# A change to a kernel

A Trainium2 kernel in raw Bass. Each change is traced through the code before it is run; then its result is given, and at the end why.

## The inputs

From the reference program:

~~~python
D_MODEL = 2048
BATCH = 1
SEQ = 256
DEPTH = 2
GRID_W = 64
N_MIXERS = 2
N_SSM_LAYERS = (DEPTH + N_MIXERS - 1) // N_MIXERS
N_NA_LAYERS = DEPTH // N_MIXERS
EXPAND = 2
SSM_D_INNER = EXPAND * D_MODEL
SSM_HEAD_DIM = 64
SSM_HEADS = SSM_D_INNER // SSM_HEAD_DIM
SSM_GROUPS = 8
SSM_STATE = 128
SSM_CONV_W = 7
SSM_CHUNK = 128
SSM_CONV_DIM = SSM_D_INNER + 2 * SSM_GROUPS * SSM_STATE
SSM_IN_DIM = SSM_D_INNER + SSM_CONV_DIM + 2 * SSM_HEADS
NA_D_INNER = EXPAND * D_MODEL
NA_HEAD_DIM = 128
NA_HEADS = NA_D_INNER // NA_HEAD_DIM
NA_WIN_H = 8
NA_WIN_W = 16
NA_IN_DIM = 4 * NA_D_INNER
NORM_EPS = 1e-5
DT_MIN = 1e-3
DT_MAX = 1e-1
kernel_name = "bidir_ssd_natten_hybrid"
_drawn_inputs = setup_inputs
def setup_inputs(seed: int = 0) -> dict:
    key = jax.random.key(seed)
    ks = jax.random.split(key, 16)
    f32 = jnp.float32
    NS, NN = N_SSM_LAYERS, N_NA_LAYERS
    x = jax.random.normal(ks[0], (BATCH, SEQ, D_MODEL), f32)
    norm_w = 1.0 + 0.02 * jax.random.normal(ks[1], (DEPTH, D_MODEL), f32)
    ssm_w_in = jax.random.normal(ks[2], (NS, D_MODEL, SSM_IN_DIM), f32) * D_MODEL ** -0.5
    ssm_conv_w = jax.random.normal(ks[3], (NS, SSM_CONV_W, SSM_CONV_DIM), f32) * SSM_CONV_W ** -0.5
    ssm_conv_b = 0.02 * jax.random.normal(ks[4], (NS, SSM_CONV_DIM), f32)
    dt0 = jnp.exp(jax.random.uniform(ks[5], (NS, 2, SSM_HEADS), f32,
                                     np.log(DT_MIN), np.log(DT_MAX)))
    ssm_dt_bias = dt0 + jnp.log(-jnp.expm1(-dt0))
    ssm_A_log = jnp.log(jax.random.uniform(ks[6], (NS, 2, SSM_HEADS), f32, 1.0, 16.0))
    ssm_D = 1.0 + 0.1 * jax.random.normal(ks[7], (NS, SSM_HEADS), f32)
    ssm_norm_w = 1.0 + 0.02 * jax.random.normal(ks[8], (NS, SSM_D_INNER), f32)
    ssm_w_out = jax.random.normal(ks[9], (NS, SSM_D_INNER, D_MODEL), f32) * SSM_D_INNER ** -0.5
    na_w_in = jax.random.normal(ks[10], (NN, D_MODEL, NA_IN_DIM), f32) * D_MODEL ** -0.5
    na_rpb = 0.1 * jax.random.normal(ks[11], (NN, NA_HEADS, 2 * NA_WIN_H - 1, 2 * NA_WIN_W - 1), f32)
    na_w_out = jax.random.normal(ks[12], (NN, NA_D_INNER, D_MODEL), f32) * NA_D_INNER ** -0.5
    final_norm_w = 1.0 + 0.02 * jax.random.normal(ks[13], (D_MODEL,), f32)
    return {"x": x, "norm_w": norm_w, "ssm_w_in": ssm_w_in, "ssm_conv_w": ssm_conv_w,
            "ssm_conv_b": ssm_conv_b, "ssm_dt_bias": ssm_dt_bias, "ssm_A_log": ssm_A_log,
            "ssm_D": ssm_D, "ssm_norm_w": ssm_norm_w, "ssm_w_out": ssm_w_out,
            "na_w_in": na_w_in, "na_rpb": na_rpb, "na_w_out": na_w_out,
            "final_norm_w": final_norm_w}
def setup_inputs(seed=0):
    import zlib
    import numpy as np
    out = dict(_drawn_inputs(seed))
    spreads = {}
    factors = {}
    for name, (base, spread) in spreads.items():
        noise = np.random.default_rng([zlib.crc32(name.encode()), seed]).standard_normal(out[name].shape)
        drawn = base * np.exp(spread * noise) if base else spread * noise
        out[name] = __import__('jax').numpy.asarray(drawn.astype(out[name].dtype))
    for name, factor in factors.items():
        out[name] = (out[name] * factor).astype(out[name].dtype)
    return out
~~~

## The kernel

This version passes the check below. Parts that the changes do not touch are left out, as marked.

~~~python
from contextlib import ExitStack
import concourse.bass as bass
from concourse import mybir
F32 = mybir.dt.float32
F32R = mybir.dt.float32r
ACT = mybir.ActivationFunctionType
ALU = mybir.AluOpType
P = 128
SEQ = 256
NT = SEQ // P
DM = 2048
DI = 4096
KM, KI = DM // P, DI // P
GROUPS = 8
GH = 8
HP = 64
TAPS = 7
NB = 512
GRID_W = 64
GRID_H = SEQ // GRID_W
HD = 128
AH = 4
EPS = 1e-5
COL_Z, COL_X, COL_B, COL_C, COL_DT = 0, DI, 2 * DI, 2 * DI + 1024, 2 * DI + 2048
SLAB = 1024
RING = 4
DT_SLABS = 2
SSM, OUT, NA, FIN = 20, 16, 32, 16
# ... lines 29 to 32 left out
A_HI, A_LO, DT, XOFF_SC, Y_SC, SKIP, NPAR = 0, 4, 8, 12, 14, 16, 17
LE, GE, GT, LT = range(4)
def wait(eng, sem, value):
    if isinstance(value, int) and value <= 0:
        return
    eng.wait_ge(sem, value)
def bidir_hybrid(nc, x, norm_w, final_w, ssm_w_in, conv_wb, dt_bias, a_log, ssm_d, ssm_nw, ssm_w_out,
                 na_w_in, rpb_rows, na_w_out, c_ident, c_tri, c_win, out):
    with ExitStack() as ctx:
        def sb(name, shape, dt=F32):
            return ctx.enter_context(nc.sbuf_tensor(name, shape, dt))
        def sem(name):
            return ctx.enter_context(nc.semaphore(name))
# ... lines 46 to 60 left out
        cur = sb("cur", [P, NPAR, GH])
# ... lines 62 to 66 left out
        rawx = front[:, 512:1536].rearrange("p (t n) -> p t n", t=NT)
        cacc = front[:, 1536:3072].rearrange("p (c n) -> p c n", c=6)
        ctanh = front[:, 3072:4096].rearrange("p (c n) -> p c n", c=4)
        work = sb("work", [P, 9984])
        va = sb("va", [P, 4, NB], F32R)
        def area(at, n, parts=NT):
            return work[:, at:at + n].rearrange("p (t n) -> p t n", t=parts)
        xs, xdtf, xdtb, xoff = (area(1024 * i, 1024) for i in range(4))
        ztanh = xdtf
        gz, yb = area(4096, 1024), area(5120, 1024)
        toff, ebuf = work[:, 6144:6656], work[:, 6656:7168]
        mf, mb = area(7168, 1024), area(8192, 1024)
        cbf, cbb, cbo = area(9216, 256), area(9472, 256), area(9728, 256)
        qs, ks, qT, kT, vt, agz = (area(1024 * i, 1024) for i in range(6))
        atanh = qs
        bias, sc, pT = area(6144, 1024), area(7168, 1024), work[:, 8192:8704]
        hcur, junk = area(8704, 1024), work[:, 7168:7680]
        fw = work[:, 0:DM]
# ... lines 85 to 89 left out
        SS, MS, RSTD, RHALF = 0, 2, 4, 6
        YSS, YCUR, YR = 8, 10, 12
        HSS, HCUR, HQ = 14, 16, 18
        MX, NMX, DEN, RDEN = 24, 28, 32, 40
        def st(c, n=1):
            return stat[:, c:c + n]
        bank = [ctx.enter_context(nc.psum_tensor(f"bank{i}", [P, NB], F32)) for i in range(8)]
        TR, XP, YA = bank[5], bank[6], bank[7]
# ... lines 98 to 100 left out
        xt0_ready, u_hi_ready, u_lo_ready = sem("xt0_ready"), sem("u_hi_ready"), sem("u_lo_ready")
# ... lines 102 to 105 left out
        cw_ready, cw_staged, par_staged = sem("cw_ready"), sem("cw_staged"), sem("par_staged")
        bc_evac, x_evac, z_evac = sem("bc_evac"), sem("x_evac"), sem("z_evac")
        bct_ready, xt_ready, xback_ready = sem("bct_ready"), sem("xt_ready"), sem("xback_ready")
        conv_init, conv_tap, ctanh_ready, conv_out = (
            sem(n) for n in ("conv_init", "conv_tap", "ctanh_ready", "conv_out"))
        cb_done, cb_evac, gz_ready, xs_evac = sem("cb_done"), sem("cb_evac"), sem("gz_ready"), sem("xs_evac")
        va_ready, xp_done, e_ready, m_ready = sem("va_ready"), sem("xp_done"), sem("e_ready"), sem("m_ready")
        xdt_ready, xoff_ready, skip_ready = sem("xdt_ready"), sem("xoff_ready"), sem("skip_ready")
        yoff_done, toff_ready, ypart_ready, ydiag_done = (
            sem(n) for n in ("yoff_done", "toff_ready", "ypart_ready", "ydiag_done"))
        ysum_ready, y_ready, ysq_ready, yss_ready = (
            sem(n) for n in ("ysum_ready", "y_ready", "ysq_ready", "yss_ready"))
        yt_ready, yt_hi_ready, yt_lo_ready = sem("yt_ready"), sem("yt_hi_ready"), sem("yt_lo_ready")
        yr_ready, x_again, o_first, o_evac, h_kept, hsq_ready, hss_ready, ht_ready, ht_hi, ht_lo = (
# ... lines 120 to 131 left out
        def slot(j):
            return (DT_SLABS + j) % RING
        def loads(phase, it, j):
            first = 1 if slot(j) < DT_SLABS else 0
            if phase == SSM0:
                return first + 6 * it + 2 + j // RING
            if phase == OUT0:
                return first + 6 * GROUPS + 4 * it + j // RING + 1
            if phase == NA0:
                return first + 6 * GROUPS + 16 + 8 * it + j // RING + 1
            return first + 6 * GROUPS + 16 + 8 * GROUPS + 4 * it + j // RING + 1
        def count(phase, it, j):
            per = {SSM0: SSM, OUT0: OUT, NA0: NA, FIN0: FIN}[phase]
            return phase + per * it + j + 1
        def act_slab(n, s, loaded):
            nc.scalar.wait_ge(raw_full[s], 16 * loaded)
            if not isinstance(n, int) or n > RING:
                nc.scalar.wait_ge(slab_used, n - RING)
            nc.scalar.activation(w_hi[:, s, :], raw[:, s, :], ACT.Copy).then_inc(hi_ready, 1)
        def dve_slab(n, s):
            nc.vector.wait_ge(hi_ready, n)
            nc.vector.tensor_tensor(w_lo[:, s, :], raw[:, s, :], w_hi[:, s, :].bitcast(F32),
                                    ALU.subtract).then_inc(lo_ready, 1)
        def pe_slab(n, s, act_hi, act_lo, kt0, kts, width, outs, first, last, shared=False, tile_free=None,
                    first_done=None):
            pe = nc.tensor
            pe.wait_ge(lo_ready, n)
            for t in range(NT):
                if tile_free is not None:
                    wait(pe, tile_free[0], tile_free[1] + t)
                for k in range(kts):
                    col = slice(k * width, (k + 1) * width)
                    a_h = act_hi[:, kt0 + k, t * P:(t + 1) * P]
                    a_l = act_lo[:, kt0 + k, t * P:(t + 1) * P]
                    opens = first and k == 0 and not (shared and t == 1)
                    closes = last and k == kts - 1
                    pe.matmul(outs[t], a_h, w_hi[:, s, col], start=opens, stop=False, skip_group_check=True)
                    pe.matmul(outs[t], a_h, w_lo[:, s, col], start=False, stop=False, skip_group_check=True)
                    mm = pe.matmul(outs[t], a_l, w_hi[:, s, col], start=False, stop=closes,
                                   skip_group_check=True)
                if t == 0 and first_done is not None:
                    mm.then_inc(first_done, 1)
            mm.then_inc(slab_used, 1)
# ... lines 175 to 182 left out
        def _(sp):
            def free(n):
                if not isinstance(n, int) or n > RING:
                    sp.wait_ge(lo_ready, n - RING)
            def load(n, s, src, k0, kts, cols, waits_for=1):
                if waits_for:
                    free(n + waits_for - 1)
                sp.dma_start(raw[:, s, :].rearrange("p (k n) -> p k n", k=kts),
                             src[:, k0:k0 + kts, cols]).then_inc(raw_full[s], 16)
# ... lines 192 to 214 left out
            def na_slabs(it, prev):
                for j in range(NA):
                    load(count(NA0, it, j), slot(j), w3, 2 * (j % 8), 2,
                         bass.ds(it * NB + (j // 8) * DI, NB))
                    if j in (28, 31):
                        load_bias(it, (j - 28) // 3)
                    if j in (2, 5) and prev is not None:
                        load_bias(prev, 2 + (j - 2) // 3)
# ... lines 223 to 238 left out
            for j in range(OUT):
                load(count(OUT0, 0, j), slot(j), w2, 2 * j, 2, slice(0, NB))
                if j == 10:
                    sp.wait_ge(xback_ready, 2 * GROUPS)
                    for t in range(NT):
                        sp.dma_start(h[:, t, :], x_v[:, t, :]).then_inc(x_again, 16)
# ... lines 245 to 267 left out
        def _(pe):
            def transpose(dst, src):
                return pe.transpose(dst, src, ident[:, :])
            def ssm_slab(it, j):
# ... lines 272 to 281 left out
                elif j < 12:
                    if j == 4:
                        wait(pe, x_evac, it)
                    pe_slab(n, s, uT_hi, uT_lo, 2 * (j - 4), 2, NB, [bank[1][:, :], bank[2][:, :]],
                            j == 4, j == 11)
                else:
                    if j == 12:
                        wait(pe, z_evac, it)
                    pe_slab(n, s, uT_hi, uT_lo, 2 * (j - 12), 2, NB, [bank[3][:, :], bank[4][:, :]],
                            j == 12, j == 19)
            def x_turn(q, r):
                for i in range(2):
                    for t in range(NT):
                        c = 2 * r + i
                        m = transpose(TR[:, i * SEQ + t * P:i * SEQ + (t + 1) * P], rawx[:, t, c * P:(c + 1) * P])
                m.then_inc(xt_ready, 1)
            def exponents(q, b):
                pe.wait_ge(va_ready, q * 4 + b + 1)
                if b > 0:
                    pe.wait_ge(e_ready, q * 4 + b)
                for i in range(4):
                    m = pe.matmul(XP[:, :], tri[:, GT if i < 2 else LT, :], va[:, i, :], start=(i == 0), stop=(i == 3))
                m.then_inc(xp_done, 1)
            def y_off(q, t):
                pe.wait_ge(xoff_ready, q * 2 + NT)
                if t == 0:
                    pe.wait_ge(xs_evac, q * 2 + 2)
                else:
                    pe.wait_ge(ysum_ready, q * 2 + 1)
                pe.matmul(YA[:, :], cbo[:, 1 - t, :], xoff[:, 1 - t, :], start=True, stop=True).then_inc(yoff_done, 1)
            def y_diag(q, t):
                pe.wait_ge(m_ready, q * 4 + 2 * t + 2)
                pe.wait_ge(xdt_ready, q * 2 + t + 1)
                pe.wait_ge(toff_ready, q * 2 + t + 1)
                for b in range(2):
                    for i in range(4):
                        cols = slice((4 * b + i) * HP, (4 * b + i + 1) * HP)
                        pe.matmul(YA[:, cols], mf[:, b, i * P:(i + 1) * P], xdtf[:, t, cols], start=True, stop=False)
                        m = pe.matmul(YA[:, cols], mb[:, b, i * P:(i + 1) * P], xdtb[:, t, cols], start=False, stop=True)
                    m.then_inc(ydiag_done, 1)
            def ssm_step(j, q):
                if j == 5:
                    pe.wait_ge(bc_evac, q + 1)
                    wait(pe, xs_evac, q * 2)
                    for c in range(2):
                        for t in range(NT):
                            m = transpose(TR[:, c * SEQ + t * P:c * SEQ + (t + 1) * P], rawbc[:, t, c * P:(c + 1) * P])
                    m.then_inc(bct_ready, 1)
                if j == 10:
                    pe.wait_ge(conv_out, q * 3 + 1)
                    for t in range(NT):
                        m = pe.matmul(TR[:, t * SEQ:(t + 1) * SEQ], cacc[:, 0, t * P:(t + 1) * P], cacc[:, 1, :],
                                      start=True, stop=True)
                    m.then_inc(cb_done, 1)
                if j == 13:
                    pe.wait_ge(x_evac, q + 1)
                    pe.wait_ge(cb_evac, q + 1)
                    x_turn(q, 0)
                if j == 17:
                    pe.wait_ge(conv_tap, q * 36 + 24)
                    x_turn(q, 1)
                if j == 15:
                    wait(pe, yt_lo_ready, q * 4)
                    exponents(q, 0)
                if j == 19:
                    exponents(q, 1)
                if j == 21:
                    pe.wait_ge(conv_out, q * 3 + 3)
                    for t in range(NT):
                        for c in range(4):
                            m = transpose((TR, YA)[t][:, c * P:(c + 1) * P], cacc[:, 2 + c, t * P:(t + 1) * P])
                        m.then_inc(xback_ready, 1)
                if j == 23:
                    y_off(q, 0)
                if j == 24:
                    exponents(q, 2)
                if j == 25:
                    y_diag(q, 0)
                if j == 26:
                    exponents(q, 3)
                if j == 27:
                    y_off(q, 1)
                if j == 29:
                    y_diag(q, 1)
                if j == 31:
                    pe.wait_ge(y_ready, q * 2 + 2)
                    pe.wait_ge(e_ready, q * 4 + 4)
                    for c in range(4):
                        for t in range(NT):
                            at = (c % 2) * SEQ + t * P
                            m = transpose((YA, XP)[c // 2][:, at:at + P], yb[:, t, c * P:(c + 1) * P])
                        if c % 2:
                            m.then_inc(yt_ready, 1)
            def out_slab(nb, j):
# ... lines 376 to 381 left out
                if isinstance(nb, int):
                    pe.wait_ge(yt_lo_ready, 2 * j + 2)
                pe_slab(count(OUT0, nb, j), slot(j), yT_hi, yT_lo, 2 * j, 2, NB, [bank[1][:, :], bank[2][:, :]],
                        j == 0, j == OUT - 1, tile_free=free, first_done=o_first if j == OUT - 1 else None)
            def out_step(j, nb):
                if j == 17:
                    pe.wait_ge(o_evac, nb * 2 + 2)
                    for c in range(4):
                        for t in range(NT):
                            at = (c % 2) * SEQ + t * P
                            m = transpose((TR, XP)[c // 2][:, at:at + P], hcur[:, t, c * P:(c + 1) * P])
                        if c % 2:
                            m.then_inc(ht_ready, 1)
            def na_slab(it, j):
                b = j // 8
                if j % 8 == 0:
                    first = isinstance(it, int)
                    if b == 0:
                        pe.wait_ge(o_evac, 8) if first else pe.wait_ge(v_evac, it)
                    if b == 1:
                        pe.wait_ge(z_evac, GROUPS) if first else pe.wait_ge(g_evac, it)
                    if b == 2:
                        pe.wait_ge(q_evac, it + 1)
# ... lines 405 to 410 left out
            def head_turn(src, banks, done):
                for i in range(AH):
                    for t in range(NT):
                        at = (i % 2) * SEQ + t * P
                        m = transpose(banks[i // 2][:, at:at + P], src[:, t, i * HD:(i + 1) * HD])
                    if i % 2:
                        m.then_inc(done, 1)
            def na_step(j, q):
                if j == 20:
                    pe.wait_ge(q_evac, q + 1)
                    wait(pe, ot_lo, q * 4)
                    head_turn(qs, (bank[0], TR), qt_ready)
                if j == 22:
# ... lines 424 to 475 left out
                for t in range(NT):
                    at = (c % 2) * SEQ + t * P
                    m = transpose(bank[c // 2][:, at:at + P], h[:, t, c * P:(c + 1) * P])
                if c % 2:
                    m.then_inc(xt0_ready, 1)
            for j in range(DT_SLABS):
                pe.wait_ge(u_lo_ready, KM)
                pe_slab(j + 1, j, uT_hi, uT_lo, 8 * j, 8, P, [bank[0][:, t * P:(t + 1) * P] for t in range(NT)],
                        j == 0, j == 1, shared=True)
            for j in range(SSM):
                ssm_slab(0, j)
                if j == 1:
                    pe.wait_ge(ap_ready, 2)
# ... lines 489 to 522 left out
        def _(act):
            def root():
                return nc.scalar.activation(st(MS, 2), st(MS, 2), ACT.Sqrt)
            def conv_start(q, banks, first, which):
                for i in range(2):
                    m = nc.scalar.activation(cacc[:, first + i, :], banks[:, i * SEQ:(i + 1) * SEQ], ACT.Identity,
                                             scale=cwc[:, first + i, 3:4], bias=cwc[:, first + i, TAPS:TAPS + 1])
                m.then_inc(conv_init, 1)
            def conv_tanh(q, first, at, which):
                act.wait_ge(conv_tap, q * 36 + 12 * (which + 1))
                if which != 1:
                    wait(act, conv_out, q * 3 + which)
                nc.scalar.activation(ctanh[:, at:at + 2, :], cacc[:, first:first + 2, :], ACT.Tanh
                                     ).then_inc(ctanh_ready, 1)
            def ssm_step(j, q):
                if j == 7:
                    act.wait_ge(slab_used, count(SSM0, q, 3))
                    for t in range(NT):
                        m = nc.scalar.activation(rawbc[:, t, :], bank[0][:, t * 2 * P:(t + 1) * 2 * P], ACT.Copy,
                                                 scale=st(RSTD + t))
                    m.then_inc(bc_evac, 1)
                if j == 9:
                    act.wait_ge(bct_ready, q + 1)
                    act.wait_ge(cw_staged, q + 1)
                    conv_start(q, TR, 0, 0)
                if j == 11:
                    conv_tanh(q, 0, 0, 0)
                if j == 15:
                    act.wait_ge(slab_used, count(SSM0, q, 11))
                    for t in range(NT):
                        m = nc.scalar.activation(rawx[:, t, :], bank[1 + t][:, :], ACT.Copy, scale=st(RSTD + t))
                    m.then_inc(x_evac, 1)
                if j == 17:
                    act.wait_ge(xt_ready, q * 2 + 1)
                    wait(act, xback_ready, q * 2)
                    conv_start(q, TR, 2, 1)
                if j == 19:
                    conv_tanh(q, 2, 2, 1)
                    exp_x(q, 0)
                if j == 20:
                    act.wait_ge(xt_ready, q * 2 + 2)
                    conv_start(q, TR, 4, 2)
                if j == 22:
                    conv_tanh(q, 4, 0, 2)
                if j == 23:
                    exp_x(q, 1)
                    act.wait_ge(slab_used, count(SSM0, q, 19))
                    for t in range(NT):
                        nc.scalar.activation(gz[:, t, :], bank[3 + t][:, :], ACT.Copy, scale=st(RHALF + t))
                        m = nc.scalar.activation(ztanh[:, t, :], bank[3 + t][:, :], ACT.Tanh, scale=st(RHALF + t))
                    m.then_inc(z_evac, 1)
                if j == 24:
                    for t in range(NT):
                        act.wait_ge(xback_ready, q * 2 + t + 1)
                        nc.scalar.activation(xs[:, t, :], (TR, YA)[t][:, :], ACT.Copy).then_inc(xs_evac, 1)
                if j == 27:
                    exp_x(q, 2)
                if j == 29:
                    exp_x(q, 3)
                if j == 34:
                    for t in range(NT):
                        act.wait_ge(y_ready, q * 2 + t + 1)
                        act.wait_ge(m_ready, q * 4 + 4)
                        if t:
                            act.wait_ge(ysq_ready, q * 2 + t)
                        nc.scalar.activation(ebuf, yb[:, t, :], ACT.Square, accum_out=st(YCUR + t)
                                             ).then_inc(ysq_ready, 1)
                    for c in range(4):
                        act.wait_ge(yt_ready, q * 2 + c // 2 + 1)
                        nc.scalar.activation(yT_hi[:, bass.ds(q * 4 + c, 1), :], (YA, XP)[c // 2][:, (c % 2) * SEQ:
                                             (c % 2 + 1) * SEQ].unsqueeze(1), ACT.Copy,
                                             scale=snw[:, bass.ds(q * 4 + c, 1)]).then_inc(yt_hi_ready, 1)
            def exp_x(q, b):
                act.wait_ge(xp_done, q * 4 + b + 1)
                if b == 0:
                    wait(act, ysq_ready, q * 2)
                wait(act, m_ready, q * 4 + b)
                nc.scalar.activation(ebuf, XP[:, :], ACT.Exp).then_inc(e_ready, 1)
            def out_step(j, nb):
                if j == 19:
# ... lines 603 to 615 left out
            def rows_out(dst, q, j_last, pair, scale, done):
                act.wait_ge(slab_used, count(NA0, q, j_last))
                for t in range(NT):
                    m = nc.scalar.activation(dst[:, t, :], bank[pair + t][:, :], ACT.Copy, scale=st(scale + t))
                m.then_inc(done, 1)
            def turned(dst, banks, ready, base, done):
                for i in range(2):
                    act.wait_ge(ready, base + i + 1)
                    nc.scalar.activation(dst[:, i, :], banks[i][:, :], ACT.Copy).then_inc(done, 1)
            def na_step(j, q):
                if j == 11:
                    wait(act, agz_ready, q * 2)
                    rows_out(qs, q, 7, 1, HQ, q_evac)
                if j == 19:
                    wait(act, kt_ready, q * 2)
                    rows_out(ks, q, 15, 3, RSTD, k_evac)
                if j == 24:
# ... lines 633 to 635 left out
                if j == 27:
                    wait(act, pv_done, q * AH)
                    rows_out(vt, q, 23, 1, RSTD, v_evac)
                if j == 35:
# ... lines 640 to 663 left out
            def fin_step(j, nb):
                if j == 18:
                    for t in range(NT):
                        act.wait_ge(f_evac, nb * 2 + t + 1)
                        act.wait_ge(hss_ready, nb + 6)
                        if t:
                            act.wait_ge(fsq_ready, nb * 2 + t)
                        nc.scalar.activation(junk, h[:, t, bass.ds(nb * NB, NB)], ACT.Square,
                                             accum_out=st(HCUR + t)).then_inc(fsq_ready, 1)
# ... lines 673 to 686 left out
            for j in range(SSM):
# ... lines 688 to 695 left out
                if j == 5:
                    act.wait_ge(dec_ready, 1)
                    nc.scalar.activation(dexp, XP[:, 0:256], ACT.Exp).then_inc(dexp_ready, 1)
                ssm_step(j, 0)
            with act.Fori(1, GROUPS) as g:
# ... lines 701 to 739 left out
        def _(dve):
            tt = nc.vector.tensor_tensor
            def mean_square(ss, n):
                nc.vector.tensor_scalar(st(MS, 2), st(ss, 2), 1.0 / n, EPS, ALU.mult, ALU.add).then_inc(ms_ready, 1)
            def heads(col, n=GH, first=0, width=HP):
                return cur[:, col, first:first + n].unsqueeze(2).to_broadcast([P, n, width])
            def by_head(ap, n=GH):
                return ap.rearrange("p (h w) -> p h w", h=n)
            def taps(q, bank_, first, which):
                dve.wait_ge(conv_init, q * 3 + which + 1)
                n = 12 * which
                for k in (0, 1, 2, 4, 5, 6):
                    lo, hi = max(0, 3 - k), min(SEQ, SEQ + 3 - k)
                    for i in range(2):
                        if k > 0:
                            dve.wait_ge(conv_tap, q * 36 + n - 1)
                        acc = cacc[:, first + i, lo:hi]
                        src = bank_[:, i * SEQ + lo + k - 3:i * SEQ + hi + k - 3]
                        nc.vector.scalar_tensor_tensor(acc, src, cwc[:, first + i, k:k + 1], acc, ALU.mult, ALU.add
                                                       ).then_inc(conv_tap, 1)
                        n += 1
            def silu(q, first, at, which):
                dve.wait_ge(ctanh_ready, q * 3 + which + 1)
                nc.vector.scalar_tensor_tensor(cacc[:, first:first + 2, :], ctanh[:, at:at + 2, :], 1.0,
                                               cacc[:, first:first + 2, :], ALU.add, ALU.mult).then_inc(conv_out, 1)
            def m_products(q, b):
                t = b // 2
                dve.wait_ge(e_ready, q * 4 + b + 1)
                if b != 1:
                    wait(dve, ydiag_done, q * 4 + (0, 0, 1, 2)[b])
                e = by_head(ebuf, 4)
                tt(by_head(mf[:, b % 2, :], 4), e, cbf[:, t, :].unsqueeze(1).to_broadcast([P, 4, P]), ALU.mult)
                tt(by_head(mb[:, b % 2, :], 4), e, cbb[:, t, :].unsqueeze(1).to_broadcast([P, 4, P]), ALU.mult
                   ).then_inc(m_ready, 1)
            def y_sum(q, t):
                dve.wait_ge(ydiag_done, q * 4 + 2 * t + 2)
                dve.wait_ge(ypart_ready, q * 2 + t + 1)
                tt(yb[:, t, :], YA[:, :], yb[:, t, :], ALU.add).then_inc(ysum_ready, 1)
                dve.wait_ge(ysum_ready, q * 2 + t + 1)
                tt(yb[:, t, :], yb[:, t, :], gz[:, t, :], ALU.mult).then_inc(y_ready, 1)
            def y_tile_off(q, t):
                dve.wait_ge(yoff_done, q * 2 + t + 1)
                dve.wait_ge(par_staged, q + 1)
                if t == 1:
                    dve.wait_ge(ypart_ready, q * 2 + 1)
                tt(by_head(toff), by_head(YA[:, :]), heads(Y_SC + t), ALU.mult).then_inc(toff_ready, 1)
            def ssm_step(j, q):
                if j == 9:
                    taps(q, TR, 0, 0)
                if j == 12:
                    silu(q, 0, 0, 0)
                if j == 14:
                    dve.wait_ge(cb_done, q + 1)
                    wait(dve, yoff_done, q * 2)
                    for t in range(NT):
                        diag = TR[:, t * (SEQ + P):t * (SEQ + P) + P]
                        tt(cbf[:, t, :], diag, tri[:, LE, :].bitcast(F32), ALU.mult)
                        tt(cbb[:, t, :], diag, tri[:, GE, :].bitcast(F32), ALU.mult)
                    nc.vector.tensor_copy(work[:, 9728:9984], TR[:, P:P + SEQ]).then_inc(cb_evac, 1)
                if j == 18:
                    taps(q, TR, 2, 1)
                if j == 19:
                    m_products(q, 0)
                if j == 20:
                    silu(q, 2, 2, 1)
                if j == 21:
                    taps(q, TR, 4, 2)
                if j == 23:
                    silu(q, 4, 0, 2)
                if j == 24:
                    m_products(q, 1)
                    dve.wait_ge(z_evac, q + 1)
                    nc.vector.scalar_tensor_tensor(gz[:, :, :], ztanh[:, :, :], 1.0, gz[:, :, :], ALU.add, ALU.mult
                                                   ).then_inc(gz_ready, 1)
                    dve.wait_ge(gz_ready, q + 1)
                if j == 25:
                    for t in range(NT):
                        dve.wait_ge(xs_evac, q * 2 + t + 1)
                        tt(by_head(xdtf[:, t, :]), by_head(xs[:, t, :]), heads(DT + 2 * t), ALU.mult)
                        tt(by_head(xdtb[:, t, :]), by_head(xs[:, t, :]), heads(DT + 2 * t + 1), ALU.mult
                           ).then_inc(xdt_ready, 1)
                if j == 26:
                    y_tile_off(q, 0)
                if j == 28:
                    y_sum(q, 0)
                if j == 29:
                    m_products(q, 2)
                if j == 30:
                    y_tile_off(q, 1)
                if j == 31:
                    m_products(q, 3)
                if j == 32:
                    y_sum(q, 1)
                if j == 34:
                    for c in range(4):
                        dve.wait_ge(yt_hi_ready, q * 4 + c // 2 * 2 + 2)
                        kt = bass.ds(q * 4 + c, 1)
                        nc.vector.scalar_tensor_tensor(yT_lo[:, kt, :], (YA, XP)[c // 2][:, (c % 2) * SEQ:
                                                       (c % 2 + 1) * SEQ].unsqueeze(1), snw[:, kt],
                                                       yT_hi[:, kt, :].bitcast(F32), ALU.mult, ALU.subtract
                                                       ).then_inc(yt_lo_ready, 1)
            def out_step(j, nb):
                if j == 17:
# ... lines 843 to 859 left out
            def na_step(j, q):
                for i in range(AH):
                    if j == 29 + 3 * i:
# ... lines 863 to 867 left out
                        m = 2 * (i % 2)
                        tt(sc[:, i % 2, :], bank[0][:, :], bias[:, i % 2, :], ALU.add).then_inc(smax, 1)
                        dve.wait_ge(smax, k * 2 + 1)
                        nc.vector.tensor_reduce(st(MX + m, 2), sc[:, i % 2, :].rearrange("p (t n) -> p t n", t=NT),
# ... lines 872 to 880 left out
                if j == 41:
# ... lines 882 to 885 left out
                    for t in range(NT):
                        tt(by_head(agz[:, t, :], AH), by_head(agz[:, t, :], AH),
                           st(RDEN + 4 * t, 4).unsqueeze(2).to_broadcast([P, AH, HD]), ALU.mult).then_inc(rgz_ready, 1)
                if j == 42:
                    dve.wait_ge(pv_done, q * AH + AH)
# ... lines 891 to 899 left out
            def fin_step(j, nb):
                if j == 17:
                    for t in range(NT):
                        if t == 0:
                            dve.wait_ge(f_first, nb + 1)
                        else:
                            dve.wait_ge(slab_used, count(FIN0, nb, FIN - 1))
                        hn = h[:, t, bass.ds(nb * NB, NB)]
                        tt(hn, bank[1 + t][:, :], hn, ALU.add).then_inc(f_evac, 1)
# ... lines 909 to 1006 left out
        def _(pool):
            tt = nc.gpsimd.tensor_tensor
            def stage_taps(q):
                wait(pool, conv_tap, q * 36)
                nc.gpsimd.tensor_copy(cwc[:, 0:1, :], cw[:, bass.ds(q + 32, 1), :])
                nc.gpsimd.tensor_copy(cwc[:, 1:2, :], cw[:, bass.ds(q + 40, 1), :])
                nc.gpsimd.tensor_copy(cwc[:, 2:6, :], cw[:, bass.ds(q * 4, 4), :]).then_inc(cw_staged, 1)
            def masked_a(q, b):
                t, h0 = b // 2, 4 * (b % 2)
                wait(pool, xp_done, q * 4 + b)
                for i in range(4):
                    d, part = i // 2, i % 2
                    m = tt(va[:, i, :].rearrange("p (h l) -> p h l", h=4),
                           tri[:, LE if d == 0 else GE, :].bitcast(F32).unsqueeze(1).to_broadcast([P, 4, P]),
                           cur[:, (A_LO if part else A_HI) + 2 * t + d, h0:h0 + 4].unsqueeze(2).to_broadcast([P, 4, P]),
                           ALU.mult)
                m.then_inc(va_ready, 1)
            def by_head(ap):
                return ap.rearrange("p (h w) -> p h w", h=GH)
            def heads(col):
                return cur[:, col, :].unsqueeze(2).to_broadcast([P, GH, HP])
            def group(q, last=False):
                wait(pool, y_ready, q * 2)
                nc.gpsimd.tensor_copy(cur[:, :, :].rearrange("p a h -> p (a h)").unsqueeze(1),
                                      par[:, bass.ds(q, 1), :]).then_inc(par_staged, 1)
                pool.wait_ge(par_staged, q + 1)
                masked_a(q, 0)
                masked_a(q, 1)
                for t in (1, 0):
                    pool.wait_ge(xs_evac, q * 2 + t + 1)
                    tt(by_head(xoff[:, t, :]), by_head(xs[:, t, :]), heads(XOFF_SC + t), ALU.mult
                       ).then_inc(xoff_ready, 1)
                wait(pool, yt_ready, q * 2)
                wait(pool, ysq_ready, q * 2)
                for t in range(NT):
                    tt(by_head(yb[:, t, :]), by_head(xs[:, t, :]), heads(SKIP), ALU.mult).then_inc(skip_ready, 1)
                masked_a(q, 2)
                y_part(q, 0)
                masked_a(q, 3)
                if not last:
                    stage_taps(q + 1)
                y_part(q, 1)
            def y_part(q, t):
                pool.wait_ge(skip_ready, q * 2 + t + 1)
                pool.wait_ge(toff_ready, q * 2 + t + 1)
                tt(yb[:, t, :], yb[:, t, :], toff, ALU.add).then_inc(ypart_ready, 1)
            def add_squares(q):
                pool.wait_ge(ysq_ready, q * 2 + 2)
                pool.wait_ge(yss_ready, q + 1)
                tt(st(YSS, 2), st(YSS, 2), st(YCUR, 2), ALU.add).then_inc(yss_ready, 1)
            def keep_h(nb):
                for t in range(NT):
                    pool.wait_ge(o_evac, nb * 2 + t + 1)
                    nc.gpsimd.tensor_copy(h[:, t, bass.ds(nb * NB, NB)], hcur[:, t, :]).then_inc(h_kept, 1)
                pool.wait_ge(hsq_ready, nb * 2 + 2)
                pool.wait_ge(hss_ready, nb + 1)
                tt(st(HSS, 2), st(HSS, 2), st(HCUR, 2), ALU.add).then_inc(hss_ready, 1)
            def mask_bias(q):
                for i in range(AH):
                    pool.wait_ge(bias_full[i % 2], q * 128 + 64 * (i // 2 + 1))
                    v = bias[:, i % 2, :].rearrange("p (t n) -> p t n", t=NT)
                    tt(v, v, win[:, :].unsqueeze(1).to_broadcast([P, NT, SEQ]), ALU.add).then_inc(bias_ready, 1)
            nc.gpsimd.memset(st(HSS, 2), 0.0).then_inc(hss_ready, 1)
            pool.wait_ge(cw_ready, 1)
# ... lines 1071 to 1084 left out
            def g8(ap):
                return ap.rearrange("p (g h) -> p g h", g=GROUPS)
# ... lines 1087 to 1109 left out
def kernel(**inputs):
# ... lines 1111 to 1118 left out
    first = _np.clip(c - 8, 0, 48)
    win = _np.where((kc >= first) & (kc < first + 16), 0.0, -1e30).astype(_np.float32)
    cols = _np.clip(_np.arange(64)[None, :] - _np.arange(64)[:, None] + 15, 0, 30)
# ... lines 1122 to 1143 left out
    for name, v in arrays.items():
        v = _np.ascontiguousarray(v)
        feed[f"in_{name}"] = v
        args.append(nc.dram_tensor(f"in_{name}", v.shape, _mybir.dt.from_np(v.dtype), kind="ExternalInput").ap())
    args.append(nc.dram_tensor("out_h", (256, 2048), _mybir.dt.float32, kind="ExternalOutput").ap())
# ... lines 1149 to 1152 left out
~~~

## The check

Each version is built for the chip and then run in the instruction-level simulator with its race detector on. The run must end, and the outputs must be finite and agree with the reference within bounds. A version can fail by a data race, a semaphore race, a deadlock, NaN or inf, wrong values, a read of memory that it has not written, or a refusal by the build. The simulator fills memory that was never written with NaN and refuses most reads of bytes that still belong to an earlier tile.

## Change 1, to the kernel above

~~~diff
--- before.py
+++ after.py
@@ -71,11 +71,10 @@
         va = sb("va", [P, 4, NB], F32R)
         def area(at, n, parts=NT):
             return work[:, at:at + n].rearrange("p (t n) -> p t n", t=parts)
-        xs, xdtf, xdtb, xoff = (area(1024 * i, 1024) for i in range(4))
-        ztanh = xdtf
+        xs, wdt, ztanh, xoff = (area(1024 * i, 1024) for i in range(4))
         gz, yb = area(4096, 1024), area(5120, 1024)
         toff, ebuf = work[:, 6144:6656], work[:, 6656:7168]
-        mf, mb = area(7168, 1024), area(8192, 1024)
+        scan = area(7168, 2048, 4)
         cbf, cbb, cbo = area(9216, 256), area(9472, 256), area(9728, 256)
         qs, ks, qT, kT, vt, agz = (area(1024 * i, 1024) for i in range(6))
         atanh = qs
@@ -110,7 +109,8 @@
             sem(n) for n in ("conv_init", "conv_tap", "ctanh_ready", "conv_out"))
         cb_done, cb_evac, gz_ready, xs_evac = sem("cb_done"), sem("cb_evac"), sem("gz_ready"), sem("xs_evac")
         va_ready, xp_done, e_ready, m_ready = sem("va_ready"), sem("xp_done"), sem("e_ready"), sem("m_ready")
-        xdt_ready, xoff_ready, skip_ready = sem("xdt_ready"), sem("xoff_ready"), sem("skip_ready")
+        xoff_ready, skip_ready, wdt_half = sem("xoff_ready"), sem("skip_ready"), sem("wdt_half")
+        wdt_ready = sem("wdt_ready")
         yoff_done, toff_ready, ypart_ready, ydiag_done = (
             sem(n) for n in ("yoff_done", "toff_ready", "ypart_ready", "ydiag_done"))
         ysum_ready, y_ready, ysq_ready, yss_ready = (
@@ -293,7 +293,8 @@
                 for i in range(2):
                     for t in range(NT):
                         c = 2 * r + i
-                        m = transpose(TR[:, i * SEQ + t * P:i * SEQ + (t + 1) * P], rawx[:, t, c * P:(c + 1) * P])
+                        m = transpose((TR, YA)[r][:, i * SEQ + t * P:i * SEQ + (t + 1) * P],
+                                      rawx[:, t, c * P:(c + 1) * P])
                 m.then_inc(xt_ready, 1)
             def exponents(q, b):
                 pe.wait_ge(va_ready, q * 4 + b + 1)
@@ -303,22 +304,23 @@
                     m = pe.matmul(XP[:, :], tri[:, GT if i < 2 else LT, :], va[:, i, :], start=(i == 0), stop=(i == 3))
                 m.then_inc(xp_done, 1)
             def y_off(q, t):
-                pe.wait_ge(xoff_ready, q * 2 + NT)
+                pe.wait_ge(xoff_ready, q * 2 + NT - t)
+                if t == 0:
+                    pe.wait_ge(e_ready, q * 4 + 4)
+                else:
+                    pe.wait_ge(toff_ready, q * 2 + 1)
+                pe.matmul(XP[:, :], cbo[:, 1 - t, :], xoff[:, 1 - t, :], start=True, stop=True).then_inc(yoff_done, 1)
+            def y_diag(q, t):
+                pe.wait_ge(m_ready, q * 4 + 2 * t + 2)
                 if t == 0:
                     pe.wait_ge(xs_evac, q * 2 + 2)
                 else:
                     pe.wait_ge(ysum_ready, q * 2 + 1)
-                pe.matmul(YA[:, :], cbo[:, 1 - t, :], xoff[:, 1 - t, :], start=True, stop=True).then_inc(yoff_done, 1)
-            def y_diag(q, t):
-                pe.wait_ge(m_ready, q * 4 + 2 * t + 2)
-                pe.wait_ge(xdt_ready, q * 2 + t + 1)
-                pe.wait_ge(toff_ready, q * 2 + t + 1)
-                for b in range(2):
-                    for i in range(4):
-                        cols = slice((4 * b + i) * HP, (4 * b + i + 1) * HP)
-                        pe.matmul(YA[:, cols], mf[:, b, i * P:(i + 1) * P], xdtf[:, t, cols], start=True, stop=False)
-                        m = pe.matmul(YA[:, cols], mb[:, b, i * P:(i + 1) * P], xdtb[:, t, cols], start=False, stop=True)
-                    m.then_inc(ydiag_done, 1)
+                for i in range(GH):
+                    cols = slice(i * HP, (i + 1) * HP)
+                    m = pe.matmul(YA[:, cols], scan[:, 2 * t + i // 4, (i % 4) * P:(i % 4 + 1) * P], xs[:, t, cols],
+                                  start=True, stop=True)
+                m.then_inc(ydiag_done, 1)
             def ssm_step(j, q):
                 if j == 5:
                     pe.wait_ge(bc_evac, q + 1)
@@ -336,36 +338,36 @@
                 if j == 13:
                     pe.wait_ge(x_evac, q + 1)
                     pe.wait_ge(cb_evac, q + 1)
+                    wait(pe, yt_lo_ready, q * 4)
                     x_turn(q, 0)
+                    x_turn(q, 1)
                 if j == 17:
                     pe.wait_ge(conv_tap, q * 36 + 24)
                     x_turn(q, 1)
                 if j == 15:
-                    wait(pe, yt_lo_ready, q * 4)
                     exponents(q, 0)
+                if j == 17:
+                    exponents(q, 1)
                 if j == 19:
-                    exponents(q, 1)
+                    exponents(q, 2)
                 if j == 21:
                     pe.wait_ge(conv_out, q * 3 + 3)
                     for t in range(NT):
                         for c in range(4):
                             m = transpose((TR, YA)[t][:, c * P:(c + 1) * P], cacc[:, 2 + c, t * P:(t + 1) * P])
                         m.then_inc(xback_ready, 1)
+                if j == 22:
+                    exponents(q, 3)
                 if j == 23:
+                    y_diag(q, 0)
+                if j == 24:
                     y_off(q, 0)
-                if j == 24:
-                    exponents(q, 2)
-                if j == 25:
-                    y_diag(q, 0)
                 if j == 26:
-                    exponents(q, 3)
+                    y_off(q, 1)
                 if j == 27:
-                    y_off(q, 1)
-                if j == 29:
                     y_diag(q, 1)
-                if j == 31:
+                if j == 30:
                     pe.wait_ge(y_ready, q * 2 + 2)
-                    pe.wait_ge(e_ready, q * 4 + 4)
                     for c in range(4):
                         for t in range(NT):
                             at = (c % 2) * SEQ + t * P
@@ -479,7 +481,7 @@
                 if c % 2:
                     m.then_inc(xt0_ready, 1)
             for j in range(DT_SLABS):
-                pe.wait_ge(u_lo_ready, KM)
+                pe.wait_ge(u_lo_ready, 8 * j + 8)
                 pe_slab(j + 1, j, uT_hi, uT_lo, 8 * j, 8, P, [bank[0][:, t * P:(t + 1) * P] for t in range(NT)],
                         j == 0, j == 1, shared=True)
             for j in range(SSM):
@@ -553,19 +555,21 @@
                         m = nc.scalar.activation(rawx[:, t, :], bank[1 + t][:, :], ACT.Copy, scale=st(RSTD + t))
                     m.then_inc(x_evac, 1)
                 if j == 17:
+                    wait(act, xback_ready, q * 2)
                     act.wait_ge(xt_ready, q * 2 + 1)
-                    wait(act, xback_ready, q * 2)
                     conv_start(q, TR, 2, 1)
+                    act.wait_ge(xt_ready, q * 2 + 2)
+                    conv_start(q, YA, 4, 2)
                 if j == 19:
-                    conv_tanh(q, 2, 2, 1)
                     exp_x(q, 0)
                 if j == 20:
-                    act.wait_ge(xt_ready, q * 2 + 2)
-                    conv_start(q, TR, 4, 2)
+                    conv_tanh(q, 2, 2, 1)
+                if j == 21:
+                    exp_x(q, 1)
                 if j == 22:
                     conv_tanh(q, 4, 0, 2)
                 if j == 23:
-                    exp_x(q, 1)
+                    exp_x(q, 2)
                     act.wait_ge(slab_used, count(SSM0, q, 19))
                     for t in range(NT):
                         nc.scalar.activation(gz[:, t, :], bank[3 + t][:, :], ACT.Copy, scale=st(RHALF + t))
@@ -575,11 +579,9 @@
                     for t in range(NT):
                         act.wait_ge(xback_ready, q * 2 + t + 1)
                         nc.scalar.activation(xs[:, t, :], (TR, YA)[t][:, :], ACT.Copy).then_inc(xs_evac, 1)
-                if j == 27:
-                    exp_x(q, 2)
-                if j == 29:
+                if j == 26:
                     exp_x(q, 3)
-                if j == 34:
+                if j == 33:
                     for t in range(NT):
                         act.wait_ge(y_ready, q * 2 + t + 1)
                         act.wait_ge(m_ready, q * 4 + 4)
@@ -745,10 +747,11 @@
                 return cur[:, col, first:first + n].unsqueeze(2).to_broadcast([P, n, width])
             def by_head(ap, n=GH):
                 return ap.rearrange("p (h w) -> p h w", h=n)
-            def taps(q, bank_, first, which):
-                dve.wait_ge(conv_init, q * 3 + which + 1)
-                n = 12 * which
-                for k in (0, 1, 2, 4, 5, 6):
+            def taps(q, bank_, first, which, half):
+                if half == 0:
+                    dve.wait_ge(conv_init, q * 3 + which + 1)
+                n = 12 * which + 6 * half
+                for k in ((0, 1, 2), (4, 5, 6))[half]:
                     lo, hi = max(0, 3 - k), min(SEQ, SEQ + 3 - k)
                     for i in range(2):
                         if k > 0:
@@ -762,30 +765,39 @@
                 dve.wait_ge(ctanh_ready, q * 3 + which + 1)
                 nc.vector.scalar_tensor_tensor(cacc[:, first:first + 2, :], ctanh[:, at:at + 2, :], 1.0,
                                                cacc[:, first:first + 2, :], ALU.add, ALU.mult).then_inc(conv_out, 1)
+            def weights(q, b):
+                t = b // 2
+                w = wdt[:, b % 2, :]
+                for i in range(4):
+                    hh = 4 * (b % 2) + i
+                    nc.vector.tensor_scalar(w[:, i * P:(i + 1) * P], cbf[:, t, :], cur[:, DT + 2 * t, hh:hh + 1],
+                                            None, ALU.mult).then_inc(wdt_half, 1)
+                for i in range(4):
+                    hh = 4 * (b % 2) + i
+                    dve.wait_ge(wdt_half, q * 16 + b * 4 + i + 1)
+                    m = nc.vector.scalar_tensor_tensor(w[:, i * P:(i + 1) * P], cbb[:, t, :],
+                                                       cur[:, DT + 2 * t + 1, hh:hh + 1], w[:, i * P:(i + 1) * P],
+                                                       ALU.mult, ALU.add)
+                m.then_inc(wdt_ready, 1)
             def m_products(q, b):
-                t = b // 2
                 dve.wait_ge(e_ready, q * 4 + b + 1)
-                if b != 1:
-                    wait(dve, ydiag_done, q * 4 + (0, 0, 1, 2)[b])
-                e = by_head(ebuf, 4)
-                tt(by_head(mf[:, b % 2, :], 4), e, cbf[:, t, :].unsqueeze(1).to_broadcast([P, 4, P]), ALU.mult)
-                tt(by_head(mb[:, b % 2, :], 4), e, cbb[:, t, :].unsqueeze(1).to_broadcast([P, 4, P]), ALU.mult
-                   ).then_inc(m_ready, 1)
+                dve.wait_ge(wdt_ready, q * 4 + b + 1)
+                tt(scan[:, b, :], ebuf, wdt[:, b % 2, :], ALU.mult).then_inc(m_ready, 1)
             def y_sum(q, t):
-                dve.wait_ge(ydiag_done, q * 4 + 2 * t + 2)
+                dve.wait_ge(ydiag_done, q * 2 + t + 1)
                 dve.wait_ge(ypart_ready, q * 2 + t + 1)
                 tt(yb[:, t, :], YA[:, :], yb[:, t, :], ALU.add).then_inc(ysum_ready, 1)
                 dve.wait_ge(ysum_ready, q * 2 + t + 1)
+                dve.wait_ge(gz_ready, q + 1)
                 tt(yb[:, t, :], yb[:, t, :], gz[:, t, :], ALU.mult).then_inc(y_ready, 1)
             def y_tile_off(q, t):
                 dve.wait_ge(yoff_done, q * 2 + t + 1)
-                dve.wait_ge(par_staged, q + 1)
                 if t == 1:
                     dve.wait_ge(ypart_ready, q * 2 + 1)
-                tt(by_head(toff), by_head(YA[:, :]), heads(Y_SC + t), ALU.mult).then_inc(toff_ready, 1)
+                tt(by_head(toff), by_head(XP[:, :]), heads(Y_SC + t), ALU.mult).then_inc(toff_ready, 1)
             def ssm_step(j, q):
-                if j == 9:
-                    taps(q, TR, 0, 0)
+                if j in (9, 10):
+                    taps(q, TR, 0, 0, j - 9)
                 if j == 12:
                     silu(q, 0, 0, 0)
                 if j == 14:
@@ -796,41 +808,42 @@
                         tt(cbf[:, t, :], diag, tri[:, LE, :].bitcast(F32), ALU.mult)
                         tt(cbb[:, t, :], diag, tri[:, GE, :].bitcast(F32), ALU.mult)
                     nc.vector.tensor_copy(work[:, 9728:9984], TR[:, P:P + SEQ]).then_inc(cb_evac, 1)
-                if j == 18:
-                    taps(q, TR, 2, 1)
-                if j == 19:
+                if j == 15:
+                    dve.wait_ge(cb_evac, q + 1)
+                    dve.wait_ge(par_staged, q + 1)
+                    weights(q, 0)
+                if j == 16:
+                    weights(q, 1)
+                if j in (17, 18):
+                    taps(q, TR, 2, 1, j - 17)
+                if j in (19, 20):
+                    taps(q, YA, 4, 2, j - 19)
+                if j == 20:
                     m_products(q, 0)
-                if j == 20:
+                if j == 21:
                     silu(q, 2, 2, 1)
-                if j == 21:
-                    taps(q, TR, 4, 2)
+                if j == 22:
+                    m_products(q, 1)
                 if j == 23:
                     silu(q, 4, 0, 2)
                 if j == 24:
-                    m_products(q, 1)
+                    weights(q, 2)
                     dve.wait_ge(z_evac, q + 1)
                     nc.vector.scalar_tensor_tensor(gz[:, :, :], ztanh[:, :, :], 1.0, gz[:, :, :], ALU.add, ALU.mult
                                                    ).then_inc(gz_ready, 1)
-                    dve.wait_ge(gz_ready, q + 1)
                 if j == 25:
-                    for t in range(NT):
-                        dve.wait_ge(xs_evac, q * 2 + t + 1)
-                        tt(by_head(xdtf[:, t, :]), by_head(xs[:, t, :]), heads(DT + 2 * t), ALU.mult)
-                        tt(by_head(xdtb[:, t, :]), by_head(xs[:, t, :]), heads(DT + 2 * t + 1), ALU.mult
-                           ).then_inc(xdt_ready, 1)
-                if j == 26:
+                    m_products(q, 2)
+                    weights(q, 3)
+                if j == 27:
+                    m_products(q, 3)
                     y_tile_off(q, 0)
                 if j == 28:
                     y_sum(q, 0)
                 if j == 29:
-                    m_products(q, 2)
-                if j == 30:
                     y_tile_off(q, 1)
                 if j == 31:
-                    m_products(q, 3)
-                if j == 32:
                     y_sum(q, 1)
-                if j == 34:
+                if j == 33:
                     for c in range(4):
                         dve.wait_ge(yt_hi_ready, q * 4 + c // 2 * 2 + 2)
                         kt = bass.ds(q * 4 + c, 1)
@@ -1032,19 +1045,19 @@
                 pool.wait_ge(par_staged, q + 1)
                 masked_a(q, 0)
                 masked_a(q, 1)
+                masked_a(q, 2)
+                masked_a(q, 3)
                 for t in (1, 0):
                     pool.wait_ge(xs_evac, q * 2 + t + 1)
                     tt(by_head(xoff[:, t, :]), by_head(xs[:, t, :]), heads(XOFF_SC + t), ALU.mult
                        ).then_inc(xoff_ready, 1)
+                if not last:
+                    stage_taps(q + 1)
                 wait(pool, yt_ready, q * 2)
                 wait(pool, ysq_ready, q * 2)
                 for t in range(NT):
                     tt(by_head(yb[:, t, :]), by_head(xs[:, t, :]), heads(SKIP), ALU.mult).then_inc(skip_ready, 1)
-                masked_a(q, 2)
                 y_part(q, 0)
-                masked_a(q, 3)
-                if not last:
-                    stage_taps(q + 1)
                 y_part(q, 1)
             def y_part(q, t):
                 pool.wait_ge(skip_ready, q * 2 + t + 1)
~~~

### Trace

1. Hunks in order.
- Layout: `xdtf`/`xdtb` become `wdt` and `ztanh` at columns 1024 and 2048. `mf`/`mb` become `scan = area(7168, 2048, 4)`.
- Semaphores: `xdt_ready` goes; `wdt_half` and `wdt_ready` come.
- PE `x_turn`: the destination is `(TR, YA)[r]`.
- PE `y_off` writes `XP`; `y_diag` uses `scan` and `xs`, with one `ydiag_done` increment per tile.
- PE `ssm_step`: both turns at j 13, the j 17 block kept, the exponents moved to 15, 17, 19, 22, and y steps moved.
- PE prologue: `u_lo_ready` wait is `8 * j + 8`.
- ACT: `conv_start(q, YA, 4, 2)` moves to j 17; `exp_x` moves to 19, 21, 23, 26; the squares move to 33.
- DVE: `taps` in halves, new `weights`, one product per block, `gz_ready` wait moved into `y_sum`.
- Pool: `masked_a` 2 and 3 come earlier, and so does `stage_taps`.

2. Space and shapes. `scan` covers 7168 to 9216, the same bytes as `mf` plus `mb`; each of its 4 parts is 512 wide, matching `ebuf`. `wdt` has 2 parts of 512, and slices `i * P` for i 0..3 fit. `ztanh` at 2048 no longer shares with anything live. No growth, so no space sum is due.

3. `weights`: are the same-engine reads ordered? `w` is written with `.then_inc(wdt_half, 1)` and read after `dve.wait_ge(wdt_half, q * 16 + b * 4 + i + 1)`. For q=0, b=0: four increments, waits 1 to 4. For b=3: base 12, waits 13 to 16. For q=7, b=3: 112+12+4 = 128 = 8·16. The counts agree. `cbf` and `cbb` are read after `cb_evac`, which is attached to the later copy on the DVE queue, and `cur` after `par_staged`. The operands are SBUF with [P,1] scalars, legal on VectorE.

4. `m_products`: `m_ready` gives 4 per group, after `e_ready` and `wdt_ready` for the same b. `scan[:, b]` of the next group is rewritten after DVE's own `y_sum` waited `ydiag_done` q*2+2, so PE has read the old contents. Closed by `dve.wait_ge(ydiag_done, q * 2 + t + 1)`.

5. Does moving the exponents make a cycle? PE at 17 needs `e_ready` 1, from ACT step 19; ACT is allowed to run four slabs ahead by `slab_used, n - RING`, so a lead of two is available. PE 19 needs `e_ready` 2 (ACT 21, after `m_ready` 1 at DVE 20). PE 22 needs 3 (ACT 23). PE 24 needs 4 (ACT 26, after `m_ready` 3 at DVE 25). PE 26 needs `toff_ready` 1 (DVE 27). Every lead is at most two. Steps from 20 on are driven from partly omitted lines, but nothing printed closes a cycle.

6. `y_off` in `XP`: t=0 waits `e_ready` q*4+4, so the last Exp has read `XP`; t=1 waits `toff_ready` q*2+1, so DVE has read the first result. `y_diag` t=0 in `YA` waits `xs_evac` 2, and t=1 waits `ysum_ready`. These close.

7. Now the x turns. At j 13 PE does `x_turn(q, 0)` into `TR` and `x_turn(q, 1)` into `YA`. At q=0 `xt_ready` goes to 1, then 2. The wait `yt_lo_ready, q * 4` keeps the `YA` write behind the earlier group's reads. ACT at j 17 waits `xt_ready` 1, reads `TR`, waits 2, then reads `YA`, raising `conv_init` to 2 and 3.

8. But the next context lines remain: `if j == 17:` with `pe.wait_ge(conv_tap, q * 36 + 24)` and `x_turn(q, 1)`. So the second turn runs again in the same group, and its destination is now `YA`. What holds this second `YA` write away from the readers of the first? Only `conv_tap` >= 24.

9. Count `conv_tap` at q=0. Chunk 0 taps take 1..12. `taps(q, TR, 2, 1, half)` at DVE 17 and 18 take n from 12 to 24. `taps(q, YA, 4, 2, half)` at DVE 19 and 20 take 25 to 36, each reading `src = bank_[:, ...]` of `YA`. When 24 is met, all twelve `YA` taps are still ahead on DVE. PE starts eight... corrected: four transposes (two chunks, two tiles) into `YA` at that moment, while DVE is free to start its tap reads.

10. Is there another edge? DVE's `YA` taps wait on `conv_init` 3, which comes from ACT, and ACT waited only for `xt_ready` 2 from j 13. Nothing after j 13 on PE is waited on by those taps, except slab `lo_ready` traffic in the other direction. PE's later `exponents(q, 1)` follow the transposes, and its `e_ready` wait is after them. `exp_x(q, 0)` uses the exponents of j 15. So the repeated write and the reads are unordered. ACT's `conv_start(q, YA, 4, 2)` is not ordered either: `conv_tap` 24 needs only `conv_init` 2, not 3.

11. The repeated data equals the first, since `rawx` is unchanged, so values at q=0 may be right. The hazard remains: the Trainium skill states that a TensorE write and a VectorE read of one PSUM bank and quadrant at once collide, identical bytes or not.

12. `xt_ready` also gains 3 per group, not 2. At q=1, `act.wait_ge(xt_ready, 3)` is already met by the third increment of q=0, so `conv_start(1, TR, 2, 1)` is no longer held behind the new turn. That is a later fault, in group 1.

13. Remaining places. `stage_taps(q+1)` still waits `conv_tap` (q+1)*36. The prologue wait 8 and 16 fits `kt0` 0 and 8 with `KM` 16. `gz_ready` is now waited before the gated product.

14. Ranking: the leftover `x_turn(q, 1)` at j 17 is met in group 0 on every schedule, before the semaphore surplus matters. The forecast is a data race on `YA` (bank 7) between PE's transposes and the DVE taps, or the ACT start.

Verdict before the run: it fails with a data race (chance of passing: 3 in 100).

### Result

The version failed with a data race.

~~~text
PsumBankConflict: PSUM bank conflict (core 0): PE WRITE(bank7) and the earlier DVE READ(bank7) both use PSUM bank 7, partitions 0-31, and nothing orders them: the earlier instruction is DVE instruction #99 and engine PE is only synchronized with DVE instructions through #96.
Prior Instruction I-5824 : DVE TensorScalarPtr out=[dt.float32@front_set+2819:[[4096, 128], [1, 253]]] in=[dt.float32@bank7_set+256:[[512, 128], [1, 253]], dt.float32@cwc_set+40:[[48, 128], [1, 1]], dt.float32@front_set+2819:[[4096, 128], [1, 253]]] op0=AluOpType.mult reverse0=False op1=AluOpType.add reverse1=False apply_transpose=False is_tensor_scalar_addr=False is_scalar_tensor_tensor=True is_tensor_tensor_scan=False negate_second_output=False  update:S[conv_tap]++1
Current Instruction I-1559 :  PE Matmult wait:S[conv_tap]>=24 out=[dt.float32@bank7_set:[[512, 128], [1, 128]]] in=[dt.float32@ident_set:[[128, 128], [1, 128]], dt.float32@front_set+768:[[4096, 128], [1, 128]]] start_tensor_calc=True stop_tensor_calc=True is_transpose=True tile_size=(128, 128) tile_position=(0, 0) 
~~~

## Trying a fix

Steps 8 to 10 found it: the PE write waiting `conv_tap` >= 24 is the leftover `x_turn(q, 1)`; DVE #99 is a `YA` tap, and PE is ordered only through #96. Deleting that duplicate also cures step 12's `xt_ready` surplus.

~~~diff
--- before.py
+++ after.py
@@ -342,7 +342,4 @@
                     x_turn(q, 0)
                     x_turn(q, 1)
-                if j == 17:
-                    pe.wait_ge(conv_tap, q * 36 + 24)
-                    x_turn(q, 1)
                 if j == 15:
                     exponents(q, 0)
~~~

With one turn per half, `xt_ready` rises by 2 per group and `YA` is written at j 13 behind `yt_lo_ready`, then not again before `conv_out` reaches `q * 3 + 3`, after every tap read. The patch adds no wait, and the two `xt_ready` increments left per group at j 13 still meet ACT's waits for `q * 2 + 1` and `q * 2 + 2` at j 17, so no new cycle. The remaining risk is a second fault in later steps or in left-out lines, for instance a use of `ydiag_done` at its old count; the printed waits agree, so a pass is likely. Chance of passing: 87 in 100.

The patched version passed the check.

The run confirms that deleting the repeated turn removes the race; the patched version was not run on a chip. The patch cures the fault, since a redundant write is gone and the j 13 turn supplies the data. It gives up no overlap and no part of the change. Step 12's surplus goes too by count, two `xt_ready` increments per group, though no failing run showed that fault alone. The printed code shows no other place to mend.

## Why change 1 failed

A PE write and a VectorE read of one PSUM bank on the same partitions must be ordered, one before the other; the message reports that nothing orders this pair. Before the change the wait for 24 was enough: turn 1 went into `TR`, whose last readers were the taps counted up to 24, and the later taps waited for it through `conv_init`. A chip whose accesses overlap would be harmed, although the rewritten values are identical (not run).

The trace in hindsight. The forecast was right. Steps 8 and 9 decided it: the kept turn and the threshold 24 against taps 25 to 36.

Step 10 is false in "Nothing after j 13 on PE is waited on by those taps, except slab `lo_ready` traffic in the other direction". `act_slab` waits `slab_used, n - RING`, and `dve_slab` waits `hi_ready`, so PE slab work reaches DVE; slab 19 needs slab 15. That does not cover j 17.

Steps 5 and 10 lean on left-out driver lines. Step 10's claim that the ACT start "is not ordered either" overlooks the same `hi_ready` chain: if each engine handles slab j before its step j, the taps of DVE step 18 follow ACT's slab 18, and so the ACT start of step 17. The driver lines are not printed, so the ACT pair stays unproved. The pass of the patched version settles step 5's cycle doubt.

To carry over. When a PSUM producer is moved earlier and given another bank, check that its old call is gone; where a call is kept, recount whether its waits order it against the readers of the bank that it now writes.
